# A change to a kernel

A Trainium2 kernel in Tile for eight cores. Each change is traced through the code before it is run; then its result is given, and at the end why.

## The inputs

From the reference program:

~~~python
D_MODEL = 1024
BATCH = 1
SEQ = 256
DEPTH = 1
HEAD_DIM = 64
DSWA_PATTERNS = ((128, 1), (512, 4), (2048, 16))
DSWA_HEADS_PER_GROUP = 4
DSWA_GROUPS = len(DSWA_PATTERNS)
DSWA_HEADS = DSWA_GROUPS * DSWA_HEADS_PER_GROUP
FOX_HEADS = 8
ATTN_BLOCK = 128
NUM_BUCKETS = 32
MAX_DISTANCE = 2048
N_EXPERTS = 32
TOP_K = 4
D_FF_EXPERT = D_MODEL
SWIGLU_LIMIT = 7.0
SWIGLU_ALPHA = 1.702
EXPERT_BLOCK = 256
RMS_EPS = 1e-6
NEG_INF = -1e30
DSWA_WIDTH = DSWA_HEADS * HEAD_DIM
DSWA_OUT_WIDTH = DSWA_HEADS_PER_GROUP * HEAD_DIM
FOX_WIDTH = FOX_HEADS * HEAD_DIM
IN_PROJ_WIDTH = 3 * DSWA_WIDTH + 3 * FOX_WIDTH + FOX_HEADS + 2 * D_MODEL
kernel_name = "hybrid_dilated_fox_moe_layer"
_drawn_inputs = setup_float32
def setup_float32(seed: int = 0) -> dict:
    key = jax.random.key(0)
    ks = jax.random.split(key, 20)
    f32 = jnp.float32
    nrm = lambda k, shape, s: jax.random.normal(k, shape, f32) * s
    return {
        "x": nrm(ks[0], (BATCH, SEQ, D_MODEL), 1.0),
        "ln1_g": 1.0 + nrm(ks[1], (DEPTH, D_MODEL), 0.02),
        "w_in": nrm(ks[2], (DEPTH, D_MODEL, IN_PROJ_WIDTH), D_MODEL ** -0.5),
        "b_forget": jnp.linspace(1.0, 6.0, FOX_HEADS, dtype=f32)[None, :] + nrm(ks[3], (DEPTH, FOX_HEADS), 0.1),
        "b_gate": nrm(ks[4], (DEPTH, 2 * D_MODEL), 0.1),
        "q_norm_a": 1.0 + nrm(ks[5], (DEPTH, HEAD_DIM), 0.02),
        "k_norm_a": 1.0 + nrm(ks[6], (DEPTH, HEAD_DIM), 0.02),
        "q_norm_b": 1.0 + nrm(ks[7], (DEPTH, HEAD_DIM), 0.02),
        "k_norm_b": 1.0 + nrm(ks[8], (DEPTH, HEAD_DIM), 0.02),
        "rel_bias": nrm(ks[9], (NUM_BUCKETS, DSWA_HEADS), 0.5),
        "w_branch_a": nrm(ks[10], (DEPTH, DSWA_OUT_WIDTH, D_MODEL), DSWA_OUT_WIDTH ** -0.5),
        "w_branch_b": nrm(ks[11], (DEPTH, FOX_WIDTH, D_MODEL), FOX_WIDTH ** -0.5),
        "w_out": nrm(ks[12], (DEPTH, D_MODEL, D_MODEL), D_MODEL ** -0.5),
        "ln2_g": 1.0 + nrm(ks[13], (DEPTH, D_MODEL), 0.02),
        "w_router": nrm(ks[14], (DEPTH, D_MODEL, N_EXPERTS), D_MODEL ** -0.5),
        "b_router": nrm(ks[15], (DEPTH, N_EXPERTS), 0.01),
        "w_gate_up": nrm(ks[16], (DEPTH, N_EXPERTS, D_MODEL, 2 * D_FF_EXPERT), D_MODEL ** -0.5),
        "b_gate_up": nrm(ks[17], (DEPTH, N_EXPERTS, 2 * D_FF_EXPERT), 0.01),
        "w_down": nrm(ks[18], (DEPTH, N_EXPERTS, D_FF_EXPERT, D_MODEL), D_FF_EXPERT ** -0.5),
        "b_down": nrm(ks[19], (DEPTH, N_EXPERTS, D_MODEL), 0.01),
    }
def setup_float32(seed=0):
    import zlib
    import numpy as np
    out = dict(_drawn_inputs(seed))
    spreads = {}
    factors = {'ln1_g': 2.784,
     'b_gate': 2.881,
     'q_norm_a': 6.904,
     'k_norm_a': 4.896,
     'q_norm_b': 7.674,
     'k_norm_b': 3.592,
     'b_gate_up': 23.79,
     'b_down': 27.471,
     'ln2_g': 2.683,
     'b_router': 4.064}
    for name, (base, spread) in spreads.items():
        noise = np.random.default_rng([zlib.crc32(name.encode()), seed]).standard_normal(out[name].shape)
        drawn = base * np.exp(spread * noise) if base else spread * noise
        out[name] = __import__('jax').numpy.asarray(drawn.astype(out[name].dtype))
    for name, factor in factors.items():
        out[name] = (out[name] * factor).astype(out[name].dtype)
    return out
def setup_inputs():
    return {k: jnp.asarray(v).astype(jnp.bfloat16) for k, v in setup_float32(0).items()}
~~~

## The kernel

This version passes the check below. Parts that the changes do not touch are left out, as marked.

~~~python
import numpy as np
import ml_dtypes
import concourse.bass as bass
from concourse import mybir
from concourse.libnrt import PhysicalAddress, get_dma_mask_from_physical
from concourse.kernels.custom_comms.subchip_allgather import plan as pair_plan
BF = mybir.dt.bfloat16
F32 = mybir.dt.float32
AF = mybir.ActivationFunctionType
ALU = mybir.AluOpType
AX = mybir.AxisListType
G8 = [list(range(8))]
CORES = ("core_a", "core_b", "hbm")
NEG = -1e30
EPS = 1e-6
CAP = 64
FIRST = 64
REST = 256 - FIRST
RING = 55
PATTERNS = ((128, 1), (512, 4), (2048, 16))
def input_shard_spec():
    return {
        "w_branch_a": (None, None, CORES),
        "w_branch_b": (None, None, CORES),
        "w_out": (None, None, CORES),
        "w_router": (None, CORES, None),
        "w_gate_up": (None, CORES, None, None),
        "b_gate_up": (None, CORES, None),
        "w_down": (None, CORES, None, None),
        "b_down": (None, CORES, None),
    }
def _t5_bucket(n):
    n_safe = np.maximum(n, 1).astype(np.float64)
    large = 16 + (np.log(n_safe / 16) / np.log(2048 / 16) * 16).astype(np.int64)
    large = np.minimum(large, 31)
    return np.where(n < 16, n, large).astype(np.int32)
def _constants():
    oh = np.zeros((32, 256), np.float32)
    oh[_t5_bucket(255 - np.arange(256)), np.arange(256)] = 1.0
    return oh.astype(ml_dtypes.bfloat16)
def kernel(tc, ins, outs):
    nc = tc.nc
    V, S, P, T, Y = nc.vector, nc.scalar, nc.gpsimd, nc.tensor, nc.sync
# ... lines 44 to 48 left out
    inorder = tc.keep_in_program_order
    def mm(*a, **k):
        return inorder(T.matmul(*a, **k))
    def tr(*a):
        return inorder(T.transpose(*a))
    w_in = ins["w_in"][0].rearrange("(k p) n -> p k n", p=128)
    with tc.sbuf_pool(name="keep", bufs=1) as keep, \
         tc.sbuf_pool(name="wts", bufs=1) as wts:
        def kt(shape, dt, name):
            return keep.tile(shape, dt, name=name)
        ident, anti, upper, diag = (kt([128, 128], BF, n)[:] for n in ("ident", "anti", "upper", "diag"))
        iota1 = kt([128, CAP], BF, "iota1")[:]
        onesb = kt([128, 128], BF, "onesb")
        P.memset(onesb[:], 1.0)
        def select(o, i, step, base, mult, op, fill):
            P.affine_select(o, i, [[step, 128]], op, fill, base=base, channel_multiplier=mult)
        select(ident, onesb[:], -1, 0, 1, ALU.is_equal, 0.0)
        every3 = kt([128, 8, 2, 128], BF, "every3")
        every4 = kt([128, 8, 2, 33], F32, "every4")
        params = kt([128, 80], F32, "params")
        bd_sb = kt([4, 1024], BF, "bd_sb")
        bslot = kt([128, 2, 1024], BF, "bslot")
        brb = kt([128, 32], BF, "brb")
        eps_t = kt([128, 1], F32, "eps_t")
        V.memset(eps_t[:], EPS)
        dmas = []
        def stream(out_ap, in_ap, depth=4):
            d = Y.dma_start(out=out_ap, in_=in_ap)
            if len(dmas) >= depth:
                tc.add_manual_dep(d.ins, dmas[-depth].ins.name,
                                  mybir.DependencyInfo(mybir.DependencyClass.Sync, mybir.DependencyReason.DATA),
                                  reason="throttle")
            dmas.append(d)
            return d
        pieces = []
        def load_upto(n):
            while len(pieces) < min(n, 96):
                i = len(pieces)
                if i < 64:
                    e, k, h = i // 16, (i % 16) // 2, i % 2
                    t = wts.tile([128, 1024], BF, name=f"w{i}", tag="w", bufs=RING)
                    src = ins["w_gate_up"][0, e, k * 128:(k + 1) * 128, h * 1024:(h + 1) * 1024]
                    if i % 4 == 0 and 12 <= i < 44:
                        stream(t[0:64, :], src[0:64, :])
                        Y.dma_start(out=t[64:128, :], in_=src[64:128, :])
                    else:
                        stream(t[:], src)
                else:
                    n_, e, h = (i - 64) // 8, 2 * (i % 8 // 4) + i % 2, (i % 4) // 2
                    t = wts.tile([128, 4, 256], BF, name=f"w{i}", tag="w", bufs=RING)
                    src = ins["w_down"][0, e, h * 512:(h + 1) * 512, n_ * 256:(n_ + 1) * 256].rearrange("(k p) n -> p k n", p=128)
                    for q, sl in enumerate((slice(0, 4),) if i < 95 else (slice(0, 2), slice(2, 3), slice(3, 4))):
                        stream(t[:, sl, :], src[:, sl, :], 4 + q)
                pieces.append(t)
        with tc.sbuf_pool(name="pa", bufs=1) as pa, tc.psum_pool(name="psa", bufs=1) as psa:
            def at(shape, dt, name):
                return pa.tile(shape, dt, name=name)
            def pb(shape, dt, name):
                return psa.tile(shape, dt, name=name, tag="b", bufs=4)
            def pd(shape, dt, name):
                return psa.tile(shape, dt, name=name, tag="d", bufs=2)
            x_sb = pa.tile([128, 2, 1024], BF, name="x_sb", tag="x", bufs=1)
            rows1 = at([8, 128], BF, "rows1")
            for a in range(2):
                (Y, S)[a].dma_start(out=x_sb[:, a, :], in_=ins["x"][0, a * 128:(a + 1) * 128, :])
            rel = at([32, 12], BF, "rel")
            P.dma_start(out=rel[:], in_=ins["rel_bias"][:, :])
            S.dma_start(out=rows1[:], in_=ins["ln1_g"][0].rearrange("(t p) -> t p", p=128))
            ov = pa.tile([32, 4, 512], BF, name="ov", tag="ov", bufs=1)
            oh, vec = ov[:, 0, 0:256], ov[0:1, 1:4, :]
            S.dma_start(out=oh, in_=oh_d[:])
            V.memset(vec, NEG)
            S.preload_act_table_set("natural_log_exp_and_others")
            j_y = pid_y // 2
            rows = at([80, 128], BF, "rows")
            V.memset(rows[64:80, :], 0.0)
            for r, (n1, n2) in enumerate((("q_norm_a", "q_norm_a"), ("q_norm_a", "q_norm_b"),
                                          ("k_norm_a", "k_norm_a"), ("k_norm_a", "k_norm_b"))):
                P.dma_start(out=rows[75 + r:76 + r, 0:64], in_=ins[n1][0:1, :])
                P.dma_start(out=rows[75 + r:76 + r, 64:128], in_=ins[n2][0:1, :])
            P.dma_start(out=rows[0:64, :], in_=ins["b_gate_up"][0].rearrange("e (t p) -> (e t) p", p=128))
            P.dma_start(out=rows[64:72, :], in_=ins["ln2_g"][0].rearrange("(t p) -> t p", p=128))
            select(anti, onesb[:], 1, -127, 1, ALU.is_equal, 0.0)
            select(upper, onesb[:], 1, 0, -1, ALU.is_ge, 0.0)
            P.memset(diag, 0.0)
            select(diag, diag, -1, 0, 1, ALU.is_ge, NEG)
            P.iota(iota1, [[1, CAP]], base=1, channel_multiplier=0, allow_small_or_imprecise_dtypes=True)
            half_y = pid_y % 2
            wx0 = at([128, 8, 2, 64], BF, "wx0")
            wx1 = at([128, 8, 3, 64], BF, "wx1")
            wv = at([128, 8, 161], BF, "wv")
            for i in range(2):
                if i == 0:
                    for g in range(3):
                        dst = wx0[:, :, g, :] if g < 2 else wx1[:, :, 0, :]
                        Y.dma_start(out=dst, in_=w_in[:, :, bass.ds(j_y * 64 + half_y * 768 + g * 256, 64)])
                else:
                    for o in range(2):
                        Y.dma_start(out=wx1[:, :, 1 + o, :], in_=w_in[:, :, bass.ds(pid_y * 64 + 2304 + o * 512, 64)])
            rowsg = at([2, 128], BF, "rowsg")
            Y.dma_start(out=rowsg[:], in_=ins["b_gate"][0, bass.ds(half_y * 1024 + j_y * 256, 256)].rearrange("(m n) -> m n", m=2))
            Y.dma_start(out=rows[74:75, :], in_=ins["ln2_g"][0:1, bass.ds(pid_y * 128, 128)])
            bfo = at([128, 1], BF, "bfo")
            Y.dma_start(out=bfo[:], in_=ins["b_forget"][0:1, bass.ds(pid_y, 1)].to_broadcast([128, 1]))
            Y.dma_start(out=wv[:, :, 0:64], in_=w_in[:, :, bass.ds(j_y * 64 + 1536 + half_y * 256, 64)])
            Y.dma_start(out=wv[:, :, 64:96], in_=w_in[:, :, bass.ds(j_y * 64 + 2048 + half_y * 32, 32)])
            Y.dma_start(out=wv[:, :, 96:160], in_=w_in[:, :, bass.ds(pid_y * 64 + 3328, 64)])
            Y.dma_start(out=wv[:, :, 160:161], in_=w_in[:, :, bass.ds(pid_y + 3840, 1)])
            wb = at([128, 4, 128], BF, "wb")
            Y.dma_start(out=wb[:], in_=ins["w_branch_b"][0].rearrange("(p k) n -> p k n", k=4))
            wg = at([128, 8, 2, 128], BF, "wg")
            Y.dma_start(out=wg[:].rearrange("p k m n -> p k (m n)"), in_=w_in[:, :, bass.ds(half_y * 1024 + j_y * 256 + 3848, 256)])
            wa = at([32, 4, 2, 128], BF, "wa")
            Y.dma_start(out=wa[:], in_=ins["w_branch_a"][0].rearrange("(j q k) n -> q j k n", q=32, k=2))
            wo = at([128, 8, 128], BF, "wo")
            Y.dma_start(out=wo[:], in_=ins["w_out"][0].rearrange("(p k) n -> p k n", k=8))
            load_upto(RING)
            wide = at([128, 384], BF, "wide")
            V.memset(wide[:], 0.0)
            V.tensor_copy(wide[:, 128:256], ident)
            epsb = at([128, 128], BF, "epsb")
            V.memset(epsb[:], 64 * EPS)
# ... lines 171 to 174 left out
            identf = at([128, 128], F32, "identf")
            V.tensor_copy(identf[:], ident)
            blk = at([128, 128], F32, "blk")
            V.memset(blk[:], 0.0)
# ... lines 179 to 182 left out
            for a in range(2):
                tp = pb([128, 8, 128], BF, f"tp{a}")
                for k in range(8):
                    tr(tp[:, k, :], x_sb[:, a, k * 128:(k + 1) * 128], ident)
                tps.append(tp)
                if a == 0:
                    tr(g1p[:], rows1[:], ident[0:8, 0:8])
                    g1c = at([128, 8], F32, "g1c")
                    inorder(V.tensor_copy(g1c[:], g1p[:]))
            ss = at([128, 2], F32, "ss")
            xj = pa.tile([128, 2304], BF, name="xj", tag="h32", bufs=2)[:, 0:1024]
# ... lines 194 to 206 left out
            prod = pa.tile([128, 1152], F32, name="prod", tag="h32", bufs=2)[:, 0:1024].rearrange("p (k t) -> p k t", k=8)
            for k in range(8):
                inorder(S.mul(prod[:, k, :], tps[0][:, k, :], g1c[:, k:k + 1]))
                inorder(V.scalar_tensor_tensor(hT[1][:, k, 128:256], tps[1][:, k, :], g1c[:, k:k + 1], hT[0][:, k, 128:256], op0=ALU.mult, op1=ALU.subtract))
            inorder(V.tensor_tensor(hT[1][:, :, 0:128], prod, hT[0][:, :, 0:128], op=ALU.subtract))
# ... lines 212 to 214 left out
            wr = at([128, 32], BF, "wr")
            P.dma_start(out=wr[:], in_=ins["w_router"][0])
            P.dma_start(out=brb[:], in_=ins["b_router"][0:1, :].to_broadcast([128, 32]))
            P.dma_start(out=bd_sb[:], in_=ins["b_down"][0])
            inorder(S.activation(r1[:], s1[:], AF.Ln))
            inorder(S.activation(r1[:], r1[:], AF.Exp, scale=-0.5))
# ... lines 221 to 234 left out
            def proj(i, part):
                if part == 0:
                    pss[i] = pb([128, 256], F32, f"xps{i}")
                ps = pss[i]
                for k in range(8):
                    mm(ps[:], lhsT=wx[i][:, k, :, :].rearrange("p a b -> p (a b)"), rhs=hT[part][:, k, :],
                       start=(part == 0 and k == 0), stop=(part == 1 and k == 7))
                if part == 1:
                    sq = pa.tile([128, 256], F32, name=f"xsq{i}", tag="sq", bufs=2)
                    inorder(S.activation(sq[:], ps[:], AF.Square))
                    sqs[i] = sq
            def norm(i):
                sp = (pd if i < 2 else pb)([128, 256], F32, f"xss{i}")
                mm(sp[:], lhsT=blk[:], rhs=sqs[i][:], start=True, stop=False)
                mm(sp[:], lhsT=epsb[:], rhs=Ds[:].rearrange("p a t -> p (a t)"), start=False, stop=True)
                rs = pa.tile([128, 256], F32, name=f"xrs{i}", tag="rs", bufs=2)
                inorder(S.activation(rs[:], sp[:], AF.Ln, scale=1.0 / 64))
                inorder(S.activation(rs[:], rs[:], AF.Exp, scale=-0.5))
                col = nrm[:, i:i + 1]
                if i < 2:
                    away = bass.ds((1 - half_v) * 128, 128)
                    inorder(V.scalar_tensor_tensor(snd[:, i, :], pss[i][:, away], col, rs[:, away], op0=ALU.mult, op1=ALU.mult))
                else:
                    kF = at([128, 256], F32, "kF")
                    inorder(V.scalar_tensor_tensor(kF[:], pss[i][:], col, rs[:], op0=ALU.mult, op1=ALU.mult))
                    qk["kF"] = kF
                rss[i] = rs
            def keep_own(i):
                col, rs = nrm[:, i:i + 1], rss[i]
                inorder(V.scalar_tensor_tensor(qkv[:, i, bass.ds(half_v, 1), :], pss[i][:, 0:128].unsqueeze(1), col, rs[:, 0:128].unsqueeze(1), op0=ALU.mult, op1=ALU.mult))
                inorder(V.scalar_tensor_tensor(qkv[:, i, 2, :], pss[i][:, 128:256], col, rs[:, 128:256], op0=ALU.mult, op1=ALU.mult))
                if i == 1:
                    inorder(V.scalar_tensor_tensor(qF[64:128, :], pss[i][64:128, :], col[64:128, :], rs[64:128, :], op0=ALU.mult, op1=ALU.mult))
# ... lines 268 to 273 left out
            for g in range(3):
                mm(vps0[g], lhsT=rel3[:, g:g + 1], rhs=reach[g](oh), start=True, stop=True)
            for g in range(3):
                inorder(S.copy(reach[g](vec[:, g, 0:256]), vps0[g]))
# ... lines 278 to 280 left out
            for g in range(3):
                sl = vec[0:1, g, bass.ds(base_p, 256)]
                P.dma_start(out=bias[:, g, :], in_=bass.AP(sl.tensor, sl.offset, [list(sl.ap[0]), [1, 128], [1, 256]]))
            proj(0, 1)
            rp = pd([128, 80], BF, "rp")
            tr(rp[:], rows[:], ident[0:80, 0:80])
            inorder(V.tensor_copy(params[:], rp[:]))
            rpg = pd([128, 2], BF, "rpg")
            tr(rpg[:], rowsg[:], ident[0:2, 0:2])
            inorder(V.tensor_copy(params[:, 72:74], rpg[:]))
            gains = at([128, 4], F32, "gains")
# ... lines 292 to 328 left out
            for a in range(2):
                for lo, n in ((0, 64), (64, 32)):
                    inorder(S.mul(sndv[:, a, lo:lo + n].rearrange("p (k q) -> p k q", k=2), vps[:, a, lo:lo + n].rearrange("p (q k) -> p k q", k=2), r1[:, a:a + 1]))
                inorder(S.mul(v_sb[:, a, 192:256], vps[:, a, 96:160], r1[:, a:a + 1]))
            def to_partner(cc, sends):
                for arm in tc.SwitchCoreId([mybir.EngineType.Pool], n=128):
                    me = pair_plan(2, arm.node_id_4 & 1)[arm.pa.phys]
                    (peer,) = (w.dst for w in me.writes if w.dst != me.phys)
                    to = PhysicalAddress.from_phys(peer)
                    for src, dst, sem in sends:
                        cc.remote_dma_fused([bass.RemoteDMATransfer(
                            dma_engine_mask=get_dma_mask_from_physical(me.phys, peer), srcs=[src],
                            dsts=[bass.Dst(dst, rid=to.rid, pnc=to.pnc, write_sem=sem.sem)], alu_op=bass.HOSTGEN_ALU_COPY)])
            with tc.collective(replica_groups=G8, shared_outs=[recv[:], recvv[:]], sems=3) as cc:
                arrived, arrivedv, passed = cc.sems
                note = cc.remote_sem_update_broadcast(passed).ins
                to_partner(cc, [(snd[:].rearrange("p i t -> p (i t)"), recv[:].rearrange("p i t -> p (i t)"), arrived),
                                (sndv[:].rearrange("p i t -> p (i t)"), recvv[:].rearrange("p i t -> p (i t)"), arrivedv)])
# ... lines 347 to 349 left out
            def place_values():
                for src, h in ((sndv, half_v), (recvv, 1 - half_v)):
                    inorder(V.tensor_copy(v_sb[:, :, bass.ds(h * 64, 64)], src[:, :, 0:64]))
                    for a in range(2):
                        inorder(V.tensor_copy(v_sb[:, a, 128:192].rearrange("p (k u) -> p k u", k=2)[:, :, bass.ds(h * 16, 16)],
                                              src[:, a, 64:96].rearrange("p (k q) -> p k q", k=2)))
            inorder(V.tensor_copy(qkv[:, :, bass.ds(1 - half_v, 1), :], recv[:].unsqueeze(2)))
            for g in range(3):
# ... lines 358 to 360 left out
            for g in range(3):
                o = sd[:, g * 256:(g + 1) * 256]
                mm(o, lhsT=qh[:, g, :], rhs=qkv[:, g // 2, 1:3, :].rearrange("p s t -> p (s t)"), start=True, stop=False)
                mm(o, lhsT=anti, rhs=bias[:, g, :], start=False, stop=True)
                if g == 0:
                    norm(2)
            sf = pb([128, 512], F32, "sf")
            kF = qk["kF"]
            o = sf[:, 0:128]
            mm(o, lhsT=qF[:, 0:128], rhs=kF[:, 0:128], start=True, stop=False)
            mm(o, lhsT=nlb[:, 0, :], rhs=upf[:], start=False, stop=False)
            mm(o, lhsT=ident, rhs=diag, start=False, stop=True)
            mm(sf[:, 128:384], lhsT=qF[:, 128:256], rhs=kF[:], start=True, stop=False)
            mm(sf[:, 128:256], lhsT=nlb[:, 0, :], rhs=upf[:], start=False, stop=False)
# ... lines 375 to 385 left out
            pf = pa.tile([128, 1152], F32, name="pf", tag="h32", bufs=2)
            pn = pa.tile([128, 1152], BF, name="pn", tag="hi", bufs=2)
# ... lines 388 to 398 left out
            pT = pa.tile([128, 9, 128], BF, name="pT", tag="hi", bufs=2)
# ... lines 400 to 421 left out
            rbs = pa.tile([128, 256], F32, name="rbs", tag="rs", bufs=2)
            S.copy(rbs[:], rb[:])
            sg = pa.tile([128, 2, 256], F32, name="sg", tag="lo", bufs=2)
# ... lines 425 to 434 left out
            ev1 = pa.tile([128, 2048], BF, name="every1", tag="ov", bufs=1)
# ... lines 436 to 449 left out
            for a in range(2):
                mm(xp[:], lhsT=xc[:, a, :], rhs=wide[:, 128 - 128 * a:384 - 128 * a], start=(a == 0), stop=False)
            for k in range(4):
                mm(br[:, 1, :], lhsT=wb[:, k, :], rhs=every1f[:, k, :], start=(k == 0), stop=(k == 3))
            for j in range(4):
                for k in range(2):
                    mm(br[:, 0, :], lhsT=wa[:, j, k, :], rhs=every1a[:, 2 * j:2 * j + 2, k, :],
                       start=(j == 0 and k == 0), stop=(j == 3 and k == 1))
            mg = pa.tile([128, 2, 256], F32, name="mg", tag="lo", bufs=2)
            V.tensor_tensor(mg[:, 0:1, :], br[:, bass.ds(half_v, 1), :], sgb[:, bass.ds(half_v, 1), :], op=ALU.mult)
# ... lines 460 to 462 left out
            every2 = pa.tile([128, 8, 256], BF, name="every2", tag="x", bufs=1)
# ... lines 464 to 467 left out
            hot = at([4, 4, 64], BF, "hot")
            inorder(V.tensor_copy(hot[:], ident[0:4, 0:4].unsqueeze(2).to_broadcast([4, 4, 64])))
            for i in range(4):
                bsp = pb([128, 512], F32, f"bsp{i}")
                mm(bsp[:], lhsT=hot[:, 2 * (i // 2):2 * (i // 2) + 2, :].rearrange("q e c -> q (e c)"),
                   rhs=bd_sb[:, (i % 2) * 512:(i % 2 + 1) * 512], start=True, stop=True)
                dst = bslot[:, i // 2, (i % 2) * 512:(i % 2 + 1) * 512]
                inorder(S.copy(dst, bsp[:]) if i % 2 else V.tensor_copy(dst, bsp[:]))
            for k in range(8):
                mm(xp[:], lhsT=wo[:, k, :], rhs=every2[:, k, :], start=False, stop=(k == 7))
            x2g = pa.tile([128, 256], F32, name="x2g", tag="rs", bufs=2)
            inorder(V.tensor_scalar(x2g[:], xp[:], params[:, 74:75], None, op0=ALU.mult))
            x2q = pa.tile([128, 256], BF, name="x2q", tag="sq", bufs=2)
# ... lines 481 to 484 left out
            for a in range(2):
                mm(lp[:, a, 0:32], lhsT=x2g[:, a * 128:(a + 1) * 128], rhs=wrf[:], start=True, stop=True)
            for a in range(2):
                mm(lp[:, a, 32:33], lhsT=x2q[:, a * 128:(a + 1) * 128], rhs=onesb[:, 0:1], start=True, stop=True)
            mine4 = kt([128, 2, 33], F32, "mine4")
            inorder(V.tensor_copy(mine4[:], lp[:]))
            mine3 = kt([128, 2, 128], BF, "mine3")
            xt = pb([128, 2, 128], BF, "xt")
            for a in range(2):
                tr(xt[:, a, :], x2b[:, a * 128:(a + 1) * 128], ident)
            inorder(S.copy(mine3[:], xt[:]))
            with tc.collective(replica_groups=G8, shared_outs=[every3[:], every4[:]], sems=2) as cc:
# ... lines 497 to 503 left out
        with tc.sbuf_pool(name="pm", bufs=1) as pm:
            def mt(shape, dt, name):
                return pm.tile(shape, dt, name=name)
            XgT = mt([128, 8, 4 * CAP], BF, "XgT")
            C = mt([128, 2, 256], BF, "C")
# ... lines 509 to 511 left out
            with tc.sbuf_pool(name="pr", bufs=1) as pr, tc.psum_pool(name="psr", bufs=1) as psr:
                def rt(shape, dt, name):
                    return pr.tile(shape, dt, name=name)
# ... lines 515 to 520 left out
                L = rt([128, 2, 32], F32, "L")
                m8 = rt([128, 2, 8], F32, "m8")
                nv = rt([128, 2], F32, "nv")
                E = rt([128, 2, 32], F32, "E")
# ... lines 525 to 527 left out
                pp = psr.tile([128, 2, 32], F32, name="pp", tag="s", bufs=1)
# ... lines 529 to 532 left out
                for a in range(2):
                    inorder(V.tensor_scalar(mask[:, a, :], L[:, a, :], m8[:, a, 3:4], None, op0=ALU.is_ge))
                mm(pp[:, 0, :], lhsT=upper, rhs=mask[:, 0, :], start=True, stop=True)
                mm(pp[:, 1, :], lhsT=onesb[:], rhs=mask[:, 0, :], start=True, stop=False)
                mm(pp[:, 1, :], lhsT=upper, rhs=mask[:, 1, :], start=False, stop=True)
                inorder(V.tensor_scalar(h2[:, 0, :, :], every3[:, :, 0, :], r2[:, 0:1], None, op0=ALU.mult))
                inorder(S.mul(h2[:, 1, :, :], every3[:, :, 1, :], r2[:, 1:2]))
                posm = rt([128, 2, 32], BF, "posm")
                cnt = psr.tile([1, 32], F32, name="cnt", tag="s2", bufs=1)
# ... lines 542 to 545 left out
                SG = mt([128, 2, 4, CAP], BF, "SG")
# ... lines 547 to 559 left out
                for k in range(8):
                    xg = psr.tile([128, 4 * CAP], F32, name=f"xg{k}", tag="xg", bufs=4)
                    for a in range(2):
                        mm(xg[:], lhsT=h2[:, a, k, :], rhs=Sel[:, a, :, :].rearrange("p e c -> p (e c)"), start=(a == 0), stop=(a == 1))
                    if k % 2 == 0:
                        inorder(V.tensor_scalar(XgT[:, k, :], xg[:], params[:, 64 + k:65 + k], None, op0=ALU.mult))
                    else:
                        S.mul(XgT[:, k, :], xg[:], params[:, 64 + k:65 + k])
                inorder(V.tensor_tensor(SG[:], Sel[:], g4[:].unsqueeze(3).to_broadcast([128, 2, 4, CAP]), op=ALU.mult))
                V.tensor_reduce(cmax[:], cnt[:, bass.ds(pid_v * 4, 4)], axis=AX.X, op=ALU.max)
                V.tensor_copy(cnt4[:], cnt[:, bass.ds(pid_v * 4, 4)])
                V.tensor_copy(pos4[:], posm[:, :, bass.ds(pid_v * 4, 4)])
            with tc.psum_pool(name="psm", bufs=1) as psm:
                mids = []
                eighth = mt([128, 128], BF, "eighth")
                V.tensor_scalar(eighth[:], ident, 0.125, None, op0=ALU.mult)
                red = mt([128, 32], BF, "red")
                V.memset(red[:], 0.0)
                with nc.allow_low_precision("0/1 entries"):
                    V.tensor_reduce(red[:, 0:16], ident.rearrange("p (r q) -> p q r", r=8), axis=AX.X, op=ALU.add)
                def overflow():
                    engines = [mybir.EngineType.PE, mybir.EngineType.Activation, mybir.EngineType.DVE, mybir.EngineType.Pool]
                    top = nc.values_load(cmax[0:1, 0:1], engines=engines, min_val=0, max_val=256)
                    with tc.If(top > FIRST, preferred_fallthrough_block=False):
                        for e in range(4):
                            own = nc.values_load(cnt4[0:1, e:e + 1], engines=engines, min_val=0, max_val=256)
                            with tc.If(own > FIRST):
                                overflow_expert(e)
                def overflow_expert(e):
                    with tc.sbuf_pool(name=f"po{e}", bufs=1) as po:
                        iota2 = po.tile([128, REST], BF, name="o_iota")
                        P.iota(iota2[:], [[1, REST]], base=FIRST + 1, channel_multiplier=0, allow_small_or_imprecise_dtypes=True)
                        oh_e = po.tile([4, 128], BF, name="o_oh")
                        V.tensor_copy(oh_e[:], ident[0:4, e:e + 1].to_broadcast([4, 128]))
                        sel = po.tile([128, 2, REST], BF, name="o_sel")
                        selg = po.tile([128, 2, REST], BF, name="o_selg")
                        V.tensor_tensor(sel[:], iota2[:].unsqueeze(1).to_broadcast([128, 2, REST]), pos4[:, :, e:e + 1].to_broadcast([128, 2, REST]), op=ALU.is_equal)
                        V.tensor_tensor(selg[:], sel[:], g4[:, :, e:e + 1].to_broadcast([128, 2, REST]), op=ALU.mult)
                        xT = po.tile([128, 8, REST], BF, name="o_xT")
                        for k in range(8):
                            xg = psm.tile([128, REST], F32, name=f"o_xg{e}{k}", tag="yb", bufs=2)
# ... lines 601 to 603 left out
                        mid = po.tile([128, 8, REST], BF, name="o_mid")
                        for t in range(8):
                            if t % 4 == 0:
                                ws = []
                                for k in range(8):
                                    w = po.tile([128, 2, 512], BF, name=f"o_w{t}{k}", tag="o_w", bufs=8)
                                    P.dma_start(out=w[:], in_=ins["w_gate_up"][0, e, k * 128:(k + 1) * 128, :].rearrange("p (h n) -> p h n", h=2)[:, :, t * 128:t * 128 + 512])
                                    ws.append(w)
                            og = psm.tile([128, REST], F32, name=f"o_g{e}{t}", tag="g", bufs=2)
                            ou = psm.tile([128, REST], F32, name=f"o_u{e}{t}", tag="u", bufs=2)
                            for h, o in enumerate((og, ou)):
                                for k in range(8):
                                    T.matmul(o[:], lhsT=ws[k][:, h, (t % 4) * 128:(t % 4 + 1) * 128], rhs=xT[:, k, :], start=(k == 0), stop=(k == 7))
                            g_ = po.tile([128, REST], F32, name=f"o_ga{t}", tag="o_ga", bufs=1)
                            u_ = po.tile([128, REST], F32, name=f"o_ua{t}", tag="o_ua", bufs=1)
# ... lines 619 to 624 left out
                        for k in range(8):
                            w = po.tile([128, 1024], BF, name=f"o_d{k}", tag="o_w", bufs=8)
                            P.dma_start(out=w[:], in_=ins["w_down"][0, e, k * 128:(k + 1) * 128, :])
                            wd.append(w)
                        for q0 in range(0, REST, 128):
                            m = min(128, REST - q0)
                            yb = po.tile([128, 1024], BF, name=f"o_yb{q0}", tag="o_yb", bufs=1)
                            for n in range(4):
                                yp = psm.tile([128, 256], F32, name=f"o_yp{e}{q0}{n}", tag="y", bufs=2)
                                for t in range(8):
                                    T.matmul(yp[0:m, :], lhsT=mid[:, t, q0:q0 + m], rhs=wd[t][:, n * 256:(n + 1) * 256], start=(t == 0), stop=(t == 7))
                                bp = psm.tile([128, 256], F32, name=f"o_bp{e}{q0}{n}", tag="y", bufs=2)
                                T.matmul(bp[0:m, :], lhsT=oh_e[:, 0:m], rhs=bd_sb[:, n * 256:(n + 1) * 256], start=True, stop=True)
                                bs = po.tile([128, 256], F32, name=f"o_bs{q0}{n}", tag="o_bs", bufs=1)
                                S.mul(bs[0:m, :], bp[0:m, :], 8.0)
                                V.scalar_tensor_tensor(yb[0:m, n * 256:(n + 1) * 256], yp[0:m, :], 8.0 / 1.702, bs[0:m, :], op0=ALU.mult, op1=ALU.add)
                            ct = psm.tile([128, 256], BF, name=f"o_ct{e}{q0}", tag="yb", bufs=2)
                            for a in range(2):
                                T.transpose(ct[0:m, a * 128:(a + 1) * 128], selg[:, a, q0:q0 + m], ident)
                            cs = po.tile([128, 256], BF, name=f"o_cs{q0}", tag="o_cs", bufs=1)
                            V.tensor_copy(cs[0:m, :], ct[0:m, :])
                            for a in range(2):
                                for n in range(2):
                                    yt = psm.tile([128, 512], F32, name=f"o_y{e}{q0}{a}{n}", tag="y", bufs=2)
                                    T.matmul(yt[:], lhsT=cs[0:m, a * 128:(a + 1) * 128], rhs=yb[0:m, n * 512:(n + 1) * 512], start=True, stop=True)
                                    dst = every3[:, 4 * n:4 * n + 4, a, :]
                                    V.tensor_tensor(dst, yt[:].rearrange("p (r d) -> p r d", r=4), dst, op=ALU.add)
                def activate(pool, nm, gp, up, bgate, bup):
                    bg = bgate.unsqueeze(2).to_broadcast([128, 8, CAP])
                    bu = bup.unsqueeze(2).to_broadcast([128, 8, CAP])
                    g_ = pool.tile([128, 8, CAP], F32, name=f"g_{nm}", tag="g_", bufs=2)
                    u_ = pool.tile([128, 8, CAP], F32, name=f"u_{nm}", tag="u_", bufs=2)
# ... lines 657 to 660 left out
                    V.tensor_scalar(u_[:], u_[:], 7.0, -7.0, op0=ALU.min, op1=ALU.max)
                    mid = pool.tile([128, 8, CAP], BF, name=f"mid{nm}")
                    V.scalar_tensor_tensor(mid[:], u_[:], 1.0, g_[:], op0=ALU.add, op1=ALU.mult)
                    return mid
                for e in range(4):
                    gp_ = psm.tile([128, 8, CAP], F32, name=f"g_ps{e}", tag="g", bufs=2)
                    up_ = psm.tile([128, 8, CAP], F32, name=f"u_ps{e}", tag="u", bufs=2)
                    for k in range(8):
                        for t in range(16):
                            h, b = t // 8, t % 8
                            mm((gp_, up_)[h][:, b, :], lhsT=pieces[16 * e + 2 * k + h][:, b * 128:(b + 1) * 128],
                                     rhs=XgT[:, k, e * CAP:(e + 1) * CAP],
                                     start=(k == 0 and b == 0), stop=(k == 7), skip_group_check=True)
                        load_upto(RING + 16 * e + 2 * k + 2)
                    mid = activate(pm, str(e), gp_, up_, params[:, e * 16:e * 16 + 8], params[:, e * 16 + 8:e * 16 + 16])
                    mids.append(mid)
                    if e == 0:
                        cp = psm.tile([128, 2, 256], BF, name="cp", tag="yb", bufs=2)
                        for a in range(2):
                            for pr_ in range(2):
                                tr(cp[:, pr_, a * 128:(a + 1) * 128], SG[:, a, 2 * pr_:2 * pr_ + 2, :].rearrange("p e c -> p (e c)"), ident)
                        V.tensor_copy(C[:], cp[:])
                        overflow()
                load_upto(96)
                yqs, ybss = {}, {}
                def early(n):
                    yqs[n] = [psm.tile([128, 256], F32, name=f"y{n}{a}", tag="gu"[a], bufs=2) for a in range(2)]
                    for a in range(2):
                        mm(yqs[n][a][:], lhsT=eighth[:], rhs=every3[:, 2 * n:2 * n + 2, a, :], start=True, stop=False)
                        if n == 3:
                            mm(yqs[n][a][:], lhsT=C[:, 1, a * 128:(a + 1) * 128], rhs=bslot[:, 1, 768:1024], start=False, stop=False)
                tail = [mt([128, 1024], BF, f"tail{i}") for i in range(2)]
                Z = tail[1][:, 0:512].rearrange("p (q t) -> p q t", q=2)
                mT = tail[0][:, 0:256].rearrange("p (q f) -> p q f", q=2)
                def fold_transposes():
                    mp = psm.tile([128, 2, 128], BF, name="mp", tag="y", bufs=2)
                    for q in range(2):
                        tr(mp[64:128, q, :], mids[3][:, 6 + q, :], ident)
                    inorder(V.tensor_copy(mT[64:128, :, :], mp[64:128, :, :]))
                def fold():
                    zp = psm.tile([128, 2, 256], F32, name="zp", tag="y", bufs=2)
                    for q in range(2):
                        mm(zp[:, q, :], lhsT=mT[64:128, q, :], rhs=C[64:128, 1, :], start=True, stop=True)
                    inorder(S.mul(Z, zp[:], 1.0 / 1.702))
                def down(n, pr_):
                    yp = psm.tile([128, 256], F32, name=f"yb{n}{pr_}", tag="yb", bufs=2)
                    last = (n, pr_) == (3, 1)
                    order = [(t, h) for t in range(8) for h in range(2)]
                    if last:
                        order = order[:8] + [(t, 0) for t in range(4, 8)] + [(4, 1), (5, 1)]
                    for t, h in order:
                        mm(yp[64 * h:64 * h + 64, :], lhsT=mids[2 * pr_ + h][:, t, :],
                           rhs=pieces[64 + 8 * n + 4 * pr_ + 2 * (t // 4) + h][:, t % 4, :], start=(t == 0), stop=(t == (5 if last and h else 7)))
                        if pr_ == 1 and (t, h) == (3, 1):
                            for a in range(2):
                                mm(yqs[n][a][:], lhsT=C[:, 0, a * 128:(a + 1) * 128], rhs=ybss[n, 0][:], start=False, stop=False)
                    ybs = pm.tile([128, 256], BF, name=f"ybs{n}{pr_}", tag="ybs", bufs=4)
                    if last:
                        inorder(S.mul(ybs[:], yp[:], 1.0 / 1.702))
                    else:
                        inorder(V.scalar_tensor_tensor(ybs[:], yp[:], 1.0 / 1.702, bslot[:, pr_, n * 256:(n + 1) * 256], op0=ALU.mult, op1=ALU.add))
                    ybss[n, pr_] = ybs
                    if last:
                        for q in range(2):
                            for a in range(2):
                                mm(yqs[n][a][:], lhsT=Z[:, q, a * 128:(a + 1) * 128], rhs=pieces[95][:, 2 + q, :], start=False, stop=False)
                yos = [mt([128, 2, 768], BF, "yo012"), mt([128, 2, 256], BF, "yo3")]
                parts = [mt([128, 2, 768], BF, "parts012"), mt([128, 2, 256], BF, "parts3")]
                er01 = tail[0][:, 0:256]
                ers = [t.rearrange("q (a d) -> q a d", a=2) for t in (tail[0][0:16, :], tail[1][0:16, 512:1024], tail[1][0:16, 0:512])]
                fins = [mt([128, 2, w], BF, f"fin{i}") for i, w in enumerate((512, 256, 256))]
                def finish(n):
                    yo = yos[n // 3][:, :, (n % 3) * 256:(n % 3 + 1) * 256]
                    for a in range(2):
                        mm(yqs[n][a][:], lhsT=C[:, 1, a * 128:(a + 1) * 128], rhs=ybss[n, 1][:], start=False, stop=True)
                    inorder(V.tensor_copy(yo[:, 0, :], yqs[n][0][:]))
                    inorder(S.copy(yo[:, 1, :], yqs[n][1][:]))
                def all_to_all(cc, sem, i):
                    return cc.remote_dma_broadcast_einops(parts[i][:], yos[i][:],
                                                          remote_sem=sem, rearrange="R (S p) a f -> S (R p) a f")
                def all_gather(cc, sem, i):
                    return cc.remote_dma_broadcast_einops(fins[i][:], ers[i],
                                                          remote_sem=sem, repeat="R p a f -> S (R p) a f")
                quads = [(c, a) for c in range(2) for a in range(2)]
                def reduced01():
                    rd = psm.tile([128, 256], F32, name="rd01", tag="y", bufs=2)
                    for q, (c, a) in enumerate(quads):
                        mm(rd[32 * q:32 * q + 32, :], lhsT=red[:], rhs=parts[0][:, a, c * 256:(c + 1) * 256], start=True, stop=True)
                    inorder(S.copy(er01, rd[:]))
                def gather01(cc, sem, i):
                    return sum(cc.remote_dma_broadcast_einops(fins[0][:, a, c * 256:(c + 1) * 256], er01[32 * q:32 * q + 16, :],
                                                              remote_sem=sem, repeat="R p f -> S (R p) f")
                               for q, (c, a) in enumerate(quads))
                def reduced(n):
                    src, dst, c = parts[n // 3], ers[(0, 0, 1, 2)[n]], (0, 256, 0, 0)[n]
                    rds = []
                    for a in range(2):
                        rd = psm.tile([16, 256], F32, name=f"rd{n}{a}", tag=("yy", ("yb", "yb"), "gu", "yy")[n][a], bufs=2)
                        mm(rd[:], lhsT=red[:, 0:16], rhs=src[:, a, (n % 3) * 256:(n % 3 + 1) * 256], start=True, stop=True)
                        rds.append(rd)
                    inorder(V.tensor_copy(dst[:, 0, c:c + 256], rds[0][:]))
                    inorder(S.copy(dst[:, 1, c:c + 256], rds[1][:]))
# ... lines 763 to 778 left out
                    def exchange(how, n, i, dst):
                        cc.wait_inc(cc.sems[n], how(cc, cc.sems[n], i), acquire=[dst[i][:]])
# ... lines 781 to 794 left out
~~~

## The check

Each version is built for the chip and then run in the instruction-level simulator with its race detector on. The run must end, and the outputs must be finite and agree with the reference within bounds. A version can fail by a data race, a semaphore race, a deadlock, NaN or inf, wrong values, a read of memory that it has not written, or a refusal by the build. The simulator fills memory that was never written with NaN and refuses most reads of bytes that still belong to an earlier tile. Tile gives a tile its slot at its first write; tiles of one tag take their slots in the order in which the code first writes them, while other ready work may be reordered; a deadlock over slots is found when the kernel is built. The race detector takes semaphore waits and drains, with what follows from them, as order. Queue order serves between TensorE's matmuls and transposes, except in the row-tile case below; on another engine it does not order a compute instruction's write after an earlier compute instruction's read, whatever the distance. It also counts as data races, when nothing orders them, two engines on one PSUM bank and 32-partition quadrant, reads included; two matmuls from different row tiles of one tiling mode into one bank and quadrant; and two Pool instructions in which different Q7 cores both read or both write the same 16 partitions, the cores being counted from each operand's start partition. A wait on an engine's compute instruction covers its earlier compute instructions. Most reads of SBUF or PSUM bytes last written under another tensor's name are refused, padding included.

## Change 1, to the kernel above

~~~diff
--- before.py
+++ after.py
@@ -81,6 +81,9 @@
             dmas.append(d)
             return d
         pieces = []
+        def down_source(i):
+            n_, e, h = (i - 64) // 8, 2 * (i % 8 // 4) + i % 2, (i % 4) // 2
+            return ins["w_down"][0, e, h * 512:(h + 1) * 512, n_ * 256:(n_ + 1) * 256].rearrange("(k p) n -> p k n", p=128)
         def load_upto(n):
             while len(pieces) < min(n, 96):
                 i = len(pieces)
@@ -94,12 +97,13 @@
                     else:
                         stream(t[:], src)
                 else:
-                    n_, e, h = (i - 64) // 8, 2 * (i % 8 // 4) + i % 2, (i % 4) // 2
                     t = wts.tile([128, 4, 256], BF, name=f"w{i}", tag="w", bufs=RING)
-                    src = ins["w_down"][0, e, h * 512:(h + 1) * 512, n_ * 256:(n_ + 1) * 256].rearrange("(k p) n -> p k n", p=128)
-                    for q, sl in enumerate((slice(0, 4),) if i < 95 else (slice(0, 2), slice(2, 3), slice(3, 4))):
-                        stream(t[:, sl, :], src[:, sl, :], 4 + q)
+                    if i < 94:
+                        stream(t[:], down_source(i))
                 pieces.append(t)
+                if i == 95:
+                    for q, (sl, p) in enumerate([(sl, p) for sl in (slice(0, 2), slice(2, 3), slice(3, 4)) for p in (94, 95)]):
+                        stream(pieces[p][:, sl, :], down_source(p)[:, sl, :], 4 + q)
         with tc.sbuf_pool(name="pa", bufs=1) as pa, tc.psum_pool(name="psa", bufs=1) as psa:
             def at(shape, dt, name):
                 return pa.tile(shape, dt, name=name)
@@ -691,26 +695,23 @@
                             mm(yqs[n][a][:], lhsT=C[:, 1, a * 128:(a + 1) * 128], rhs=bslot[:, 1, 768:1024], start=False, stop=False)
                 tail = [mt([128, 1024], BF, f"tail{i}") for i in range(2)]
                 Z = tail[1][:, 0:512].rearrange("p (q t) -> p q t", q=2)
-                mT = tail[0][:, 0:256].rearrange("p (q f) -> p q f", q=2)
+                mT = tail[0][:, 0:128]
                 def fold_transposes():
-                    mp = psm.tile([128, 2, 128], BF, name="mp", tag="y", bufs=2)
+                    mp = psm.tile([128, 128], BF, name="mp", tag="y", bufs=2)
                     for q in range(2):
-                        tr(mp[64:128, q, :], mids[3][:, 6 + q, :], ident)
-                    inorder(V.tensor_copy(mT[64:128, :, :], mp[64:128, :, :]))
+                        tr(mp[64 * q:64 * q + 64, :], mids[2 + q][:, 7, :], ident)
+                    inorder(V.tensor_copy(mT, mp[:]))
                 def fold():
                     zp = psm.tile([128, 2, 256], F32, name="zp", tag="y", bufs=2)
                     for q in range(2):
-                        mm(zp[:, q, :], lhsT=mT[64:128, q, :], rhs=C[64:128, 1, :], start=True, stop=True)
+                        mm(zp[:, q, :], lhsT=mT[64 * q:64 * q + 64, :], rhs=C[64 * q:64 * q + 64, 1, :], start=True, stop=True)
                     inorder(S.mul(Z, zp[:], 1.0 / 1.702))
                 def down(n, pr_):
                     yp = psm.tile([128, 256], F32, name=f"yb{n}{pr_}", tag="yb", bufs=2)
                     last = (n, pr_) == (3, 1)
-                    order = [(t, h) for t in range(8) for h in range(2)]
-                    if last:
-                        order = order[:8] + [(t, 0) for t in range(4, 8)] + [(4, 1), (5, 1)]
-                    for t, h in order:
+                    for t, h in [(t, h) for t in range(7 if last else 8) for h in range(2)]:
                         mm(yp[64 * h:64 * h + 64, :], lhsT=mids[2 * pr_ + h][:, t, :],
-                           rhs=pieces[64 + 8 * n + 4 * pr_ + 2 * (t // 4) + h][:, t % 4, :], start=(t == 0), stop=(t == (5 if last and h else 7)))
+                           rhs=pieces[64 + 8 * n + 4 * pr_ + 2 * (t // 4) + h][:, t % 4, :], start=(t == 0), stop=(t == (6 if last else 7)))
                         if pr_ == 1 and (t, h) == (3, 1):
                             for a in range(2):
                                 mm(yqs[n][a][:], lhsT=C[:, 0, a * 128:(a + 1) * 128], rhs=ybss[n, 0][:], start=False, stop=False)
@@ -723,7 +724,7 @@
                     if last:
                         for q in range(2):
                             for a in range(2):
-                                mm(yqs[n][a][:], lhsT=Z[:, q, a * 128:(a + 1) * 128], rhs=pieces[95][:, 2 + q, :], start=False, stop=False)
+                                mm(yqs[n][a][:], lhsT=Z[:, q, a * 128:(a + 1) * 128], rhs=pieces[94 + q][:, 3, :], start=False, stop=False)
                 yos = [mt([128, 2, 768], BF, "yo012"), mt([128, 2, 256], BF, "yo3")]
                 parts = [mt([128, 2, 768], BF, "parts012"), mt([128, 2, 256], BF, "parts3")]
                 er01 = tail[0][:, 0:256]
~~~

### Trace

1. The diff, hunk by hunk.
   - Hunk 1 adds `down_source(i)`, which returns the DRAM view of one `w_down` piece.
   - Hunk 2 changes `load_upto`: pieces below 94 load whole, 94 and 95 get a tile without a load, and six slice DMAs follow at `i == 95`. It touches tag "w" (RING 55) and the `dmas` list.
   - Hunk 3a makes `mT` `tail[0][:, 0:128]` and `mp` a [128, 128] BF tile, tag "y". The transposes take `mids[2 + q][:, 7, :]` to partitions 64q..64q+63, and one copy follows.
   - Hunk 3b makes `fold` use partitions 64q..64q+63 of `mT` and `C`, writing `zp[:, q, :]`.
   - Hunk 3c makes the last `down` run t = 0..6 for both halves, stop at t = 6.
   - Hunk 4 makes the Z matmuls read `pieces[94 + q][:, 3, :]`.

2. Indices of `down_source`.
   - i = 64: n_ = 0, e = 0, h = 0.
   - i = 79: n_ = 1, i % 8 = 7, e = 2 + 1 = 3, h = 3 // 2 = 1.
   - i = 94: n_ = 30 // 8 = 3, i % 8 = 6, e = 2, h = 2 // 2 = 1.
   - i = 95: e = 3, h = 1.
   These are the removed formulas unchanged. The k slices 0..3 of pieces 94 and 95 are t = 4..7, so slice 3 is t = 7 of experts 2 and 3.

3. Do pieces 94 and 95 get all their bytes, and in slot order? The comprehension gives (0:2, 94), (0:2, 95), (2:3, 94), (2:3, 95), (3:4, 94), (3:4, 95), with q = 0..5. Slices 0:2, 2:3 and 3:4 cover all four k. Piece 94 is first written before 95, so the tag order is 93, 94, 95. `pieces.append(t)` stands before the `if i == 95` block, so `pieces[95]` exists when used. Every later reader finds its slice written.

4. Can the deferred load deadlock? `load_upto(RING + 16e + 2k + 2)` at e = 0, k = 0 asks for 57 and at e = 1, k = 0 for 73. At e = 2, k = 3 it asks for 95, which makes tile 94 without a write. At e = 2, k = 4 it asks for 97, capped at 96, so i = 95 runs and all six DMAs are issued. With 55 slots, 94 follows piece 39 (e = 2, k = 3, h = 1) and 95 follows piece 40 (e = 2, k = 4, h = 0). Both are read by matmuls written before that call. The throttle names `dmas[-depth]` with depth 4 to 9, always an earlier DMA. No cycle forms.

5. `fold_transposes`. Each `mids[2 + q][:, 7, :]` is [128, 64] BF, so the output is 64 partitions × 128, at partitions 0 and 64. Contraction spans all 128 rows, so both are full row tiles and differ only in column tile. They write different quadrants, in a bank of their own (256 bytes per partition). A BF output from BF input is legal for a transpose, and 128 is even. The copy then reads `mp[:]`, all 128 partitions of which the two transposes wrote. `mT` is written 0:128 × 0:128 before any read. The Vector engine reads one PSUM operand and writes SBUF, which is legal. Clean.

6. Values of the fold. `C[:, 1, :]` comes from `SG[:, a, 2:4, :]` transposed, so partition 64q + c holds expert 2 + q, slot c. `mT[64q + c, f]` is expert 2 + q's mid at slot c. Hence `Z[:, q, :]` is [f, token] for expert 2 + q at t = 7, scaled by 1/1.702. It multiplies `pieces[94 + q][:, 3, :]`, that same expert's t = 7 rows. `down(3, 1)` now stops at t = 6 for both halves, so each t is counted once: 7 direct plus 1 folded. The arithmetic agrees. The condition `(t, h) == (3, 1)` is still met in the new order.

7. Operand starts in `fold`. For q = 0, lhsT and rhs both start at partition 0 with K = 64. For q = 1, both start at partition 64 with K = 64. Matching starts make both legal. They select different row tiles: rows 0–63 and rows 64–127.

8. Where do those two matmuls write? `zp = psm.tile([128, 2, 256], F32, ...)` is 2 × 256 × 4 = 2048 bytes per partition, exactly one PSUM bank.
   - q = 0 writes bytes 0–1023 of all 128 partitions from row tile 0.
   - q = 1 writes bytes 1024–2047 of all 128 partitions from row tile 64.
   Both outputs span all four quadrants of the one bank, and both have the same tile shape (64 rows by 128 columns), one tiling mode. Before the change both read partitions 64:128, a single row tile, so the question did not arise.

9. Does anything order the pair? `mm` wraps `inorder`, which fixes their place on the TensorE queue. The Trainium skill's PSUM page says that different row tiles may not access one bank at the same time, that software must synchronise them, and that two such writes of one tiling mode into one bank and quadrant raise the collision error, at four or more fp32 columns per matmul. The check likewise withholds queue order across row tiles. A semaphore wait would be needed between q = 0 and q = 1. The second's inputs are `mT`, written by the one Vector copy that q = 0 already needs, and `C`, written long before. Neither comes from an instruction that waits for q = 0. No instruction stands between them in the loop; `inorder(S.mul(Z, zp[:], ...))` comes after both. No automatic wait helps either: between two TensorE instructions on one bank of one tile, with no other engine's access between them, only queue order is given. The pair is unordered.

10. Do earlier or other row-tile pairs matter? The column-tiled writes of `down` contract over 128 rows, and `reduced01` too, so they stay in full row tiles. The Z matmuls contract over 128 partitions. None adds a second case.

11. Reuse of `tail`. `mT` shares bytes with `er01` and `Z` with `ers[2]`. These are views of the same tiles, so dependency tracking covers the later writes after the earlier reads. `mT` shrank in columns and spread to partitions 0:63; `er01` already covers those. The calls placing `fold` and `fold_transposes` are in lines left out, but no placement puts a wait inside the two-trip loop.

12. Weighing. Loads, slots, values and transposes hold. The fault is the pair in `fold`: row tiles 0 and 64 into the single bank of `zp`, present on every schedule because the order is fixed back to back with nothing waited on. The values would be right in the simulator otherwise, so no other failure comes ahead. The forecast is a data race reported on the PSUM bank of `zp`.

Verdict before the run: it fails with a data race (chance of passing: 4 in 100).

### Result

The version failed with a data race.

~~~text
concourse.bass_interp.WorkerRaceCondition: Worker process crashed during simulation: 1 (exit code 1), 2 (exit code 1), 3 (exit code 1), 4 (exit code 1), 5 (exit code 1), 6 (exit code 1), 7 (exit code 1), 8 (exit code 1)
Worker 1 raised bass_rust.PsumBankConflict: PSUM bank conflict (core 0): PE WRITE(zp_3834) and the earlier PE WRITE(zp_3834) both use PSUM bank 7, partitions 0-31, and nothing orders them: the earlier instruction is PE instruction #1603 and engine PE is only synchronized with PE instructions through #1561. PSUM collision: two Tensor Engine matmuls from different row tiles (stationary operands at SBUF partitions 0 and 64, tiling mode 64x128) write the same PSUM bank quadrant (partitions 0-127 and 0-127) without ordering. The PE array runs different row tiles of one tiling mode concurrently; on  [cut]
Prior Instruction I-3835 :  PE Matmult out=[dt.float32@zp_3834_set:[[512, 128], [1, 256]]] in=[dt.bfloat16@C_1144_set+256:[[512, 64], [1, 256]], dt.bfloat16@tail0_3729_set:[[1024, 64], [1, 128]]] start_tensor_calc=True stop_tensor_calc=True tile_size=(64, 128) tile_position=(0, 0) ldweights=False  layer=timed_kernel
Current Instruction I-3836 :  PE Matmult out=[dt.float32@zp_3834_set+256:[[512, 128], [1, 256]]] in=[dt.bfloat16@C_1144_set+33024:[[512, 64], [1, 256]], dt.bfloat16@tail0_3729_set+65536:[[1024, 64], [1, 128]]] start_tensor_calc=True stop_tensor_calc=True tile_size=(64, 128) tile_position=(64, 0) ldweights=False  update:S[PE_88]+=2 layer=timed_kernel
Prior Instruction Traceback:
File "kernel.py", line 772, in kernel
fold()
File "kernel.py", line 707, in fold
mm(zp[:, q, :], lhsT=mT[64 * q:64 * q + 64, :], rhs=C[64 * q:64 * q + 64, 1, :], start=True, stop=True)
File "kernel.py", line 51, in mm
return inorder(T.matmul(*a, **k))
~~~

## Trying a fix

Steps 8 and 9 found this fault: the message's I-3835 and I-3836 are `fold`'s q = 0 and q = 1 matmuls, tile positions (0, 0) and (64, 0), both writing `zp`, PSUM bank 7, unordered. A repair must give each row tile its own bank.

~~~diff
--- before.py
+++ after.py
@@ -703,8 +703,9 @@
                     inorder(V.tensor_copy(mT, mp[:]))
                 def fold():
-                    zp = psm.tile([128, 2, 256], F32, name="zp", tag="y", bufs=2)
+                    zps = [psm.tile([128, 256], F32, name=f"zp{q}", tag="y", bufs=2) for q in range(2)]
                     for q in range(2):
-                        mm(zp[:, q, :], lhsT=mT[64 * q:64 * q + 64, :], rhs=C[64 * q:64 * q + 64, 1, :], start=True, stop=True)
-                    inorder(S.mul(Z, zp[:], 1.0 / 1.702))
+                        mm(zps[q][:], lhsT=mT[64 * q:64 * q + 64, :], rhs=C[64 * q:64 * q + 64, 1, :], start=True, stop=True)
+                    for q in range(2):
+                        inorder(S.mul(Z[:, q, :], zps[q][:], 1.0 / 1.702))
                 def down(n, pr_):
                     yp = psm.tile([128, 256], F32, name=f"yb{n}{pr_}", tag="yb", bufs=2)
~~~

Two live tiles of tag "y" occupy different banks, so the row tiles no longer meet. The tag keeps two slots, and the PSUM total is unchanged. The new risk is slot order: one `zp` tile must take the slot of `mp`, which its Vector copy releases; both matmuls already need that copy, so no cycle appears. Values of `Z` stay the same. A later fault in the last `down` could still have been hidden, but its arithmetic agrees. Chance of passing: 88 in 100.

The patched version passed the check.

The run confirms that two banks satisfy the check and that no further fault shows; the patched version was not run on a chip. The fault is cured: no order is added between the two matmuls. It gives up a second "y" slot while both products are live, and one `S.mul` becomes two. The try's "must give each row tile its own bank" is too strong: a wait between the two matmuls, or one row tile for both, would also cure the fault. With two slots and both `zps` tiles live, one of them does take the slot that `mp` had; that no other "y" tile holds that slot in between, so that the Vector copy is the release waited for, rests on calls in lines left out.

## Why change 1 failed

The deciding rule, that different row tiles of one tiling mode may not write one bank and quadrant unordered, stands in the stated check and on the Trainium skill's PSUM page. Before the change both trips of `fold` read `mT[64:128, ...]` and `C[64:128, 1, :]`, one row tile, where queue order suffices.

A chip would likely be harmed: that page measured error 1004 for such writes at four or more fp32 columns, and these have 256. This kernel on a chip: not run.

The trace in hindsight. The forecast before the run was right, for the true cause: steps 8 and 9 decide the case, and both hold.

Recounted: `i == 95` issues six DMAs; pieces 94 and 95 reuse the slots of 94 - 55 = 39 and 95 - 55 = 40, both read by matmuls written before the call that asks for 97; t = 7 of experts 2 and 3 is folded once each.

The patched version keeps the loads, the transposes and the t split, and its pass bears out steps 3 to 6 in the check. Step 11 did not see the call sites, but its claim that no placement puts a wait inside the loop rests on the printed body of `fold`, and the message bears it out. No second fault showed.

To carry over. Where a change leaves several matmuls with contractions of 64 rows or fewer writing one PSUM bank and quadrant, compare their row tiles. If these differ within one tiling mode, look for a wait between the matmuls or a bank for each row tile.
